# A change to a kernel

A Trainium2 kernel in raw Bass. Each change is traced through the code before it is run; then its result is given, and at the end why.

## The inputs

From the reference program:

~~~python
D_MODEL = 1024
BATCH = 1
SEQ = 256
DEPTH = 1
DEC_BATCH = 8
DEC_SEQ = 1
PAST_LEN = 2048
PAGE_SIZE = 128
N_META = 16
D_POOL = D_MODEL // 2
N_POOL_GROUPS = 4
POOL_GROUP = D_POOL // N_POOL_GROUPS
POOL_WINDOWS = (2, 4, 8, 16)
POOL_BUF = max(POOL_WINDOWS) - 1
D_CONV = D_MODEL // 2
CONV_WIDTH = 3
CONV_BUF = CONV_WIDTH - 1
D_IN_PROJ = D_POOL + 3 * D_CONV + 2 * D_MODEL
N_EXPERTS = 32
TOP_K = 4
D_FF = D_MODEL
SWIGLU_LIMIT = 7.0
SWIGLU_ALPHA = 1.702
MOE_BLOCK = 128
RMS_EPS = 1e-5
kernel_name = 'hybrid_pool_shortconv_moe_step'
_drawn_inputs = setup_inputs
def setup_inputs(seed: int = 0) -> dict:
    key = jax.random.key(seed)
    ks = jax.random.split(key, 24)
    n = jax.random.normal
    f32 = jnp.float32
    return {
        'x_prompt': n(ks[0], (BATCH, SEQ, D_MODEL), f32),
        'x_sample': n(ks[1], (DEC_BATCH, DEC_SEQ, D_MODEL), f32),
        'state_pool': n(ks[2], (DEPTH, DEC_BATCH, POOL_BUF, D_POOL), f32),
        'state_conv': n(ks[3], (DEPTH, DEC_BATCH, CONV_BUF, D_CONV), f32),
        'meta_tokens': n(ks[4], (N_META, D_MODEL), f32),
        'g_mix': 1.0 + 0.01 * n(ks[5], (DEPTH, D_MODEL), f32),
        'w_in': n(ks[6], (DEPTH, D_MODEL, D_IN_PROJ), f32) * D_MODEL ** -0.5,
        'w_pool_grp': n(ks[7], (DEPTH, N_POOL_GROUPS, POOL_GROUP, POOL_GROUP), f32) * POOL_GROUP ** -0.5,
        'pool_scale': 1.0 + 0.02 * n(ks[8], (DEPTH, D_POOL), f32),
        'w_pool_up': n(ks[9], (DEPTH, D_POOL, D_MODEL), f32) * D_POOL ** -0.5,
        'w_conv': n(ks[10], (DEPTH, CONV_WIDTH, D_CONV), f32) * CONV_WIDTH ** -0.5,
        'w_conv_out': n(ks[11], (DEPTH, D_CONV, D_MODEL), f32) * D_CONV ** -0.5,
        'w_o': n(ks[12], (DEPTH, D_MODEL, D_MODEL), f32) * D_MODEL ** -0.5,
        'g_ffn': 1.0 + 0.01 * n(ks[13], (DEPTH, D_MODEL), f32),
        'w_router': n(ks[14], (DEPTH, D_MODEL, N_EXPERTS), f32) * D_MODEL ** -0.5,
        'b_router': 0.01 * n(ks[15], (DEPTH, N_EXPERTS), f32),
        'w_gu': n(ks[16], (DEPTH, N_EXPERTS, D_MODEL, 2 * D_FF), f32) * D_MODEL ** -0.5,
        'b_gu': 0.01 * n(ks[17], (DEPTH, N_EXPERTS, 2 * D_FF), f32),
        'w_down': n(ks[18], (DEPTH, N_EXPERTS, D_FF, D_MODEL), f32) * D_FF ** -0.5,
        'b_down': 0.01 * n(ks[19], (DEPTH, N_EXPERTS, D_MODEL), f32),
        'g_final': 1.0 + 0.01 * n(ks[20], (D_MODEL,), f32),
    }
def setup_inputs(seed=0):
    import zlib
    import numpy as np
    out = dict(_drawn_inputs(seed))
    spreads = {}
    factors = {'b_gu': 8.0, 'b_down': 8.0, 'g_final': 5.868}
    for name, (base, spread) in spreads.items():
        noise = np.random.default_rng([zlib.crc32(name.encode()), seed]).standard_normal(out[name].shape)
        drawn = base * np.exp(spread * noise) if base else spread * noise
        out[name] = __import__('jax').numpy.asarray(drawn.astype(out[name].dtype))
    for name, factor in factors.items():
        out[name] = (out[name] * factor).astype(out[name].dtype)
    return out
~~~

## The kernel

This version passes the check below. Parts that the changes do not touch are left out, as marked.

~~~python
from contextlib import ExitStack
import concourse.bass as bass
from concourse import mybir
ALU = mybir.AluOpType
ACT = mybir.ActivationFunctionType
AXX = mybir.AxisListType.X
F32 = mybir.dt.float32
F32R = mybir.dt.float32r
BF16 = mybir.dt.bfloat16
I32 = mybir.dt.int32
U32 = mybir.dt.uint32
P = 128
D = 1024
KT = D // P
HALF = 512
CH = HALF // P
META, PROMPT, SAMPLE = 16, 256, 8
TOK = PROMPT + SAMPLE
COLS = META + TOK
NT = 3
WINDOWS = (2, 4, 8, 16)
PBUF, CBUF, CW = 15, 2, 3
E, TOPK = 32, 4
SLOTS = 64
ROUNDS = -(-TOK // SLOTS)
ITEMS = ROUNDS * E
LIMIT, ALPHA, EPS = 7.0, 1.702, 1e-5
PARTS_AT = (0, 32, 64)
ORDER = (2, 0, 1)
BD_AT = (32, 64, 96)
AHEAD = 6
WIN_SLOTS = 6
LAST_BANKS = (6, 0, 2)
NCHUNK = 32
# ... lines 35 to 40 stand in the diff
RANK_BANKS = (6, 4, 6)
COUNT_BANK = 7
TURN_BANKS = ((5, 6), (7, 0))
def build(nc, x_prompt, x_sample, state_pool, state_conv, meta_tokens, g_mix, w_in, w_pool_grp, pool_scale,
          w_pool_up, w_conv, w_conv_out, w_o, g_ffn, w_router, b_router, w_gu, b_gu, w_down, b_down, g_final,
          y_prompt, y_sample, new_pool_prompt, new_conv_prompt, new_pool_sample, new_conv_sample):
    with ExitStack() as ctx:
        def sb(name, shape, dt=F32):
            return ctx.enter_context(nc.sbuf_tensor(name, shape, dt))
        def sem(name):
            return ctx.enter_context(nc.semaphore(name))
        with nc.sbuf_tensor("win_low", [P, WIN_SLOTS, 2 * D], F32R) as win_low, \
                nc.sbuf_tensor("win_high", [P, 2, 2 * D], F32R) as win_high, \
                nc.sbuf_tensor("h_high", [P, KT, COLS], F32R) as h_high, \
                nc.sbuf_tensor("values", [P, 10880 - KT * COLS], F32), \
                nc.sbuf_tensor("cb_high", [P, CH, TOK], F32R) as cb_high, \
                nc.sbuf_tensor("pa_low", [P, CH, TOK], F32R) as pa_low, \
                nc.sbuf_tensor("cb_low", [P, CH, TOK], F32R) as cb_low, \
                nc.sbuf_tensor("between", [P, 14336 - 10880 - 3 * CH * TOK], F32), \
                nc.sbuf_tensor("pa_high", [P, CH, TOK], F32R) as pa_high, \
                nc.sbuf_tensor("end_of_ring", [P, 8 * 2 * D - 14336 - CH * TOK], F32), \
                nc.sbuf_tensor("h_low", [P, KT, COLS], F32R) as h_low, \
                nc.sbuf_tensor("rest_of_half", [P, CH * D - KT * COLS], F32), \
                nc.sbuf_tensor("pool_low", [P, CH, D], F32R) as pool_low:
            pass
        with nc.sbuf_tensor("first_slots", [P, 4, 2 * D], F32), \
                nc.sbuf_tensor("wo_high_1", [P, KT, HALF], F32R) as wo_high_1, \
                nc.sbuf_tensor("wo_low_1", [P, KT, HALF], F32R) as wo_low_1, \
                nc.sbuf_tensor("second_slots", [P, 7, 2 * D], F32), \
                nc.sbuf_tensor("m_low", [P, KT, PROMPT], F32R) as m_low, \
                nc.sbuf_tensor("wo_low_0", [P, KT, HALF], F32R) as wo_low_0, \
                nc.sbuf_tensor("wo_high_0", [P, KT, HALF], F32R) as wo_high_0:
            pass
        gu_ring = sb("gu_ring", [P, 2 * KT, 2 * D])
        down_ring = sb("down_ring", [P, KT, D])
        Y = sb("Y", [P, NT, D])
        with nc.sbuf_tensor("m_high", [P, 7, HALF], F32R) as m_high:
            pass
        XP = sb("XP", [P, 7, D], BF16)
        work = sb("work", [P, 2112])
        table = sb("table", [P, ITEMS + 2, 2 * NT])
        bias_gu = sb("bias_gu", [P, E, 2, CH, 2])
        ident = sb("ident", [P, P])
        slot_no = sb("slot_no", [P, 2 * SLOTS])
        pick = sb("pick", [P, NT, SLOTS], BF16)
        pick_first = sb("pick_first", [P, SLOTS])
        first_scale = sb("first_scale", [P, 1])
        pick_twice = sb("pick_twice", [P, NT, 2 * SLOTS])
        XgT = sb("XgT", [P, KT, SLOTS])
        with nc.sbuf_tensor("junk", [P, 2 * NT * P], BF16) as junk, \
                nc.sbuf_tensor("before_spread", [P, NT * P], F32) as before_spread:
            pass
        spread = sb("spread", [P, NT, P], F32R)
        spread_last = sb("spread_last", [P, NT, P], F32R)
        slot_gate = sb("slot_gate", [P, 1])
        slot_gate_last = sb("slot_gate_last", [P, 1])
        actT = sb("actT", [P, CH, 2, SLOTS])
        with nc.sbuf_tensor("rest_high", [P, HALF], F32) as rest_high, \
                nc.sbuf_tensor("rest_low", [P, HALF], F32) as rest_low:
            pass
        y_high = sb("y_high", [P, HALF], F32R)
        y_low = sb("y_low", [P, HALF], F32R)
        params = sb("params", [P, 32])
        cur = sb("cur", [P, NT])
        cur_back = sb("cur_back", [P, 2 * NT])
        stat = sb("stat", [P, 4, NT])
        more_sb = sb("more_sb", [P, 1], I32)
        PS = ctx.enter_context(nc.psum_tensor("PS", [P, 8, HALF], F32))
        hgu = work[:, 0:1024]
        sig = work[:, 1024:1536]
        act_last = work[:, HALF:2 * HALF].rearrange("p (j h s) -> p j h s", j=CH, h=2)
# ... lines 112 to 118 left out
        down_last = gu_ring[:, 0:4, :].rearrange("p s (k n) -> p (s k) n", k=2)
        g_fin_all = gu_ring[:, 4, 0:D]
# ... lines 121 to 129 left out
        mT = low[:, 14336:16384].rearrange("p (k t) -> p k t", t=PROMPT)
        mT_samp = sb("mT_samp", [P, KT, SAMPLE])
        below = sb("below", [P, P])
        bgu_rows = low[0:E, 6656:8704]
        pool_rows = low[0:SAMPLE * PBUF, 8704:9216]
        conv_rows = low[0:SAMPLE * CBUF, 9216:9728]
        param_rows = low[0:16, 9728:9856]
        g_mix_all = low[:, 15360:15360 + D]
        gffn_rows = low[0:CH, 9856:9856 + 2 * P]
# ... lines 139 to 145 stand in the diff
        br_all = sb("br_all", [P, E])
        bdown_rows = [Y[at:at + E, 2, :] for at in BD_AT]
        GT = [work[at:at + E, 1536:1536 + P] for at in BD_AT]
        rests = {(2, 0): rest_high[:], (2, 1): rest_low[:],
                 (0, 0): actT[:].rearrange("p j h s -> p (j h s)"), (0, 1): XgT[:].rearrange("p k s -> p (k s)"),
                 (1, 0): rest_high[:], (1, 1): rest_low[:]}
        early = [pick_twice[:].rearrange("p t s -> p (t s)"), before_spread[:]]
        taken = [0, 0]
        def route(where, n):
# ... lines 155 to 158 left out
        ones = sb("ones", [P, P], BF16)
        below_small = sb("below_small", [P, P], BF16)
        mask_small = sb("mask_small", [P, NT, E], BF16)
# ... lines 162 to 172 left out
        wo_half = [down_ring[:, 0:CH, :].rearrange("p a b -> p (a b)").rearrange("p (k n) -> p k n", k=KT),
# ... lines 174 to 179 left out
        pool_up = down_ring[:, CH:2 * CH, :]
# ... lines 181 to 261 left out
        pick_ready = sem("pick_ready")
        twice_ready = sem("twice_ready")
        gathered = sem("gathered")
        xg_ready = sem("xg_ready")
        spread_turned = sem("spread_turned")
        spread_ready = sem("spread_ready")
# ... lines 268 to 284 left out
        last_landed = [sem(f"last_landed{q}") for q in range(CH)]
# ... lines 286 to 303 left out
        def _(sp):
            sp.dma_start(Y[:, 0, :], x_prompt[0, 0:P, :]).then_inc(x_landed[0], 16)
            sp.dma_start(g_mix_all, g_mix.to_broadcast([P, D])).then_inc(gmix_landed, 16)
# ... lines 307 to 339 left out
            def load_down(e, h, dynamic):
# ... lines 341 to 343 left out
                sp.dma_start(down_ring[:, CH * h:CH * h + CH, :].rearrange("p j n -> p (j n)"), src
# ... lines 345 to 376 left out
            with sp.Fori(0, AHEAD) as pair:
                i = sp.snap(2 * pair + 1)
                e1 = sp.snap(2 * pair + 2)
                e2 = sp.snap(2 * pair + 3)
                e3 = sp.snap(2 * pair + 4)
# ... lines 382 to 386 left out
            with sp.Fori(0, E // 2 - 2 - AHEAD) as pair:
                i = sp.snap(2 * pair + (2 * AHEAD + 2))
                e1 = sp.snap(2 * pair + (2 * AHEAD + 3))
                e2 = sp.snap(2 * pair + (2 * AHEAD + 4))
# ... lines 391 to 397 left out
            more = sp.value_load(more_sb[0:1, 0:1], min_val=0, max_val=ROUNDS - 1)
            with sp.If(more > 0):
                with sp.Fori(0, more) as r:
                    with sp.Fori(0, E // 2) as pair:
                        e0 = sp.snap(2 * pair)
                        e1 = sp.snap(2 * pair + 1)
                        e_before = sp.snap((2 * pair + (E - 1)) % E)
                        before = sp.snap(r * E + 2 * pair + (E - 1))
# ... lines 406 to 409 left out
            sp.wait_ge(gu_used, more * (8 * E) + 8 * (E - 1))
            for q in range(CH):
                h, j = q // 2, 2 * (q % 2)
                sp.dma_start(down_last[:, 2 * q:2 * q + 2, :],
                             w_down[0, E - 1, HALF * h:HALF * h + HALF, :].rearrange("(p j) n -> p j n", j=CH
                                                                                     )[:, j:j + 2, :]
                             ).then_inc(last_landed[q], 16)
            sp.dma_start(g_fin_all, g_final.rearrange("(a n) -> a n", a=1).to_broadcast([P, D])
# ... lines 418 to 425 left out
        def _(pool):
# ... lines 427 to 429 left out
            nc.gpsimd.iota(scr_a.bitcast(I32)[:, 0:2 * SLOTS], pattern=[[0, 2], [1, SLOTS]], base=0,
# ... lines 431 to 437 left out
            nc.gpsimd.tensor_copy(slot_no[:], scr_a.bitcast(I32)[:, 0:2 * SLOTS]).then_inc(consts, 1)
# ... lines 439 to 444 left out
        def _(act):
# ... lines 446 to 453 left out
            for t in range(NT):
# ... lines 455 to 458 left out
                nc.scalar.activation(stat[rows, 2, t:t + 1], stat[rows, 0, t:t + 1], ACT.Sqrt, scale=1.0 / D,
                                     bias=eps[rows, :]).then_inc(rooted, 1)
# ... lines 461 to 488 left out
            for n, (high, turned) in enumerate(zip(h_pieces(h_high), turned_pieces())):
# ... lines 490 to 492 left out
                nc.scalar.activation(high, turned, ACT.Copy).then_inc(h_rounded, 1)
# ... lines 494 to 563 left out
            def half_squares(n, t, h):
# ... lines 565 to 569 left out
                if h:
                    act.wait_ge(squared, NT + n + 1)
                    nc.scalar.activation(stat[rows, 2, t:t + 1], stat[rows, 0, t:t + 1], ACT.Sqrt, scale=1.0 / D,
                                         bias=stat[rows, 1, t:t + 1]).then_inc(rooted, 1)
# ... lines 574 to 629 left out
            def back(i, way=spread, gate=slot_gate, bank=4):
                act.wait_ge(spread_turned, i + 1)
                nc.scalar.activation(way[:].rearrange("p t s -> p (t s)"), PS[:, bank, 0:NT * P],
                                     ACT.Copy).then_inc(spread_ready, 1)
                nc.scalar.activation(gate[:], PS[:, bank, NT * P:NT * P + 1], ACT.Copy).then_inc(spread_ready, 1)
            def high(i, gate=slot_gate, bank=4):
                act.wait_ge(down_used, 4 * i + 4)
                act.wait_ge(spread_ready, 2 * i + 2)
                nc.scalar.activation(y_high[:], PS[:, bank, :], ACT.Copy, scale=gate[:]).then_inc(high_ready, 1)
# ... lines 639 to 652 stand in the diff
                high(before)
            keep_gate(0, True)
            act.wait_ge(gt_turned, 1)
            act.wait_ge(gt_kept, 1)
            for t in range(NT):
                cols = P if t < 2 else SAMPLE
                nc.scalar.activation(GT[t][:, 0:cols], PS[0:E, 4, P * t:P * t + cols], ACT.Copy).then_inc(gt_kept, 1)
# ... lines 660 to 675 stand in the diff
        @block.tensor
        def _(pe):
            mm = nc.tensor.matmul
            pe.wait_ge(consts, 8)
            def warm(n):
                for _ in range(n):
                    mm(PS[:, 0, 0:P], ident[:], ident[:], start=True, stop=True)
            warm(WARM[0])
            for t in range(NT):
# ... lines 685 to 713 left out
            for n in range(NCHUNK):
# ... lines 715 to 723 left out
                def product(k, part, first, final):
                    w, h = parts[part]
                    return mm(PS[:, n % 4, 0:COLS - lo], w[:, k, P * (n % 2):P * (n % 2) + P], h[:, k, lo:COLS],
                              start=first, stop=final)
# ... lines 728 to 751 left out
                if n == 23:
# ... lines 753 to 755 left out
                    for g in range(CH):
                        mm(PS[:, 4 + g, 0:TOK], grp[:, g, :], pmT[:, g, :], start=True, stop=True
                           ).then_inc(grp_done, 1)
            def branch(n, m, weights, values):
                parts = tuple(zip(weights, values))
                for k in range(CH):
                    for part, (w, x) in enumerate(parts):
                        last = mm(PS[:, 4 + n % 4, 0:TOK], w[:, k, P * m:P * m + P], x[:, k, :],
# ... lines 764 to 783 left out
            def out_highs(t, h, ks=range(KT)):
                for k in ks:
                    pe.wait_ge(wo_rounded, 2 * h + k // 4 + 1)
                    pe.wait_ge(m_rounded, k + 1)
                    mm(PS[:, 2 * t + h, :], m_high_of(k)[:, t, :], wo_high[h][:, k, :], start=(k == 0), stop=False)
                    pe.wait_ge(m_split, k + 1)
                    last = mm(PS[:, 2 * t + h, :], m_low[:, k, P * t:P * t + P], wo_high[h][:, k, :],
                              start=False, stop=False)
                return last
            def out_lows(t, h, ks=range(KT)):
                for k in ks:
                    pe.wait_ge(wo_split, 2 * h + k // 4 + 1)
                    last = mm(PS[:, 2 * t + h, :], m_high_of(k)[:, t, :], wo_low[h][:, k, :], start=False,
# ... lines 797 to 812 left out
            def route_rows(t, ks=range(KT)):
                rows = P if t < 2 else SAMPLE
                for k in ks:
                    last = mm(PS[0:rows, LOGIT_BANKS[t], E * t:E * t + E], x2T[:, k, P * t:P * t + rows], wr[:, k, :],
# ... lines 817 to 819 left out
            def count(at, lhsT, t, start, stop):
                return mm(PS[:, RANK_BANKS[at] if at < NT else COUNT_BANK, E * at:E * at + E], lhsT, mask_small[:, t, :], start=start, stop=stop)
            def fill(n):
                for _ in range(n):
                    mm(PS[:, 3, :], ones[:], XP[:, 0, 0:HALF], start=True, stop=True)
# ... lines 825 to 829 left out
            for k in range(KT):
                for q in range(4):
                    last = mm(PS[32 * q:32 * q + SAMPLE, 4, 0:256], mT_samp[:, k, :],
# ... lines 833 to 860 left out
            count(2, below_small[:], 2, True, True).then_inc(ranks, 1)
# ... lines 862 to 867 left out
            count(0, ones[:], 2, True, False)
            count(0, below_small[:], 0, False, True).then_inc(ranks, 1)
            count(1, ones[:], 2, True, False)
            count(1, ones[:], 0, False, False)
# ... lines 872 to 874 left out
            def gather_parts(k, parts, first, final):
                m, q = divmod(k, 2)
                for n, (part, t) in enumerate(parts):
                    last = mm(PS[:, 5, SLOTS * k:SLOTS * k + SLOTS],
                              XP[:, part, 2 * P * m:2 * P * m + 2 * P].rearrange("t (p r) -> t r p", r=2)[:, q, :],
                              pick[:, t, :], start=(first and n == 0), stop=(final and n == len(parts) - 1))
# ... lines 881 to 887 left out
            count(1, below_small[:], 1, False, True).then_inc(ranks, 1)
            for n, t in enumerate(ORDER):
                last = count(3, ones[:], t, n == 0, n == NT - 1)
            last.then_inc(counted, 1)
            pe.wait_ge(pick_ready, 1)
            for k in range(KT):
                last = mm(PS[:, 5, SLOTS * k:SLOTS * k + SLOTS], by_row(P, 1, k), pick_first[:], start=False,
# ... lines 895 to 903 left out
            def gather():
                for k in range(KT):
                    last = gather_parts(k, ((0, 0), (2, 0), (4, 0), (1, 1), (3, 1), (5, 1), (6, 2)), True, True)
                last.then_inc(gathered, 1)
            def scatter(t, way=spread, bank=6, bias=False):
                halves = [(h, slice(SLOTS * h, SLOTS * h + SLOTS)) for h in range(2)]
                if bias:
                    for h, _ in halves:
                        mm(PS[:, bank + h, :], GT[t], bdown_rows[t][:, HALF * h:HALF * h + HALF],
                           start=True, stop=False)
                for h, rows in halves:
                    mm(PS[:, bank + h, :], way[rows, t, :], y_high[rows, :], start=not bias, stop=False)
# ... lines 916 to 927 stand in the diff
                        pe.wait_ge(gu_landed[CH * u + k // 2], landed)
# ... lines 929 to 940 stand in the diff
                    nc.tensor.transpose(PS[:, bank, P * t:P * t + P], pick_twice[:, t, :], ident[:])
                for t in range(NT):
# ... lines 943 to 949 stand in the diff
                    if landed and f % 2 == 0:
                        pe.wait_ge(landed[f // 2], 16)
                    elif not landed and f % CH == 0:
                        pe.wait_ge(down_landed[f // CH], 16 * i + 16)
                    for h in range(2):
                        last = mm(PS[SLOTS * h:SLOTS * h + SLOTS, bank, :], acts[:, f % 4, f // 4, :],
                                  weights[:, f, HALF * h:HALF * h + HALF], start=(f == 0), stop=(f == KT - 1))
                    if f % 2:
                        last.then_inc(down_used, 1)
# ... lines 959 to 965 stand in the diff
                for j in range(CH):
                    last = nc.tensor.transpose(PS[:, 2, P * j:P * j + P], by_j[:, 0, j, :], ident[:])
                last.then_inc(gate_turned, 1)
                pe.wait_ge(up_kept, i + 1)
                for j in range(CH):
                    last = nc.tensor.transpose(PS[:, 3, P * j:P * j + P], by_j[:, 1, j, :], ident[:])
                last.then_inc(up_turned, 1)
            def item(i, u, landed, before=None, two_before=None, bias=None):
                gate_up(i, u, landed, two_before, bias)
                if before is not None:
                    way_back(before)
                pe.wait_ge(pick_ready, i + 2)
                gather()
                if before is not None:
                    down(before)
                turn(i)
            gate_up(0, 0, 32, None)
            turn_gates()
            pe.wait_ge(pick_ready, 2)
            pe.wait_ge(third_part, 6)
            gather()
            turn(0)
# ... lines 988 to 1016 stand in the diff
            count = [0]
            def step(ins):
                count[0] += 1
                ins.then_inc(dve, 1)
                v.wait_ge(dve, count[0])
            def mark(ins):
                count[0] += 1
                ins.then_inc(dve, 1)
            def done():
                v.wait_ge(dve, count[0])
# ... lines 1027 to 1041 left out
            def rstd(n, tiles):
                ts(stat[:, 1, tiles], stat[:, 0, tiles], 1.0 / D, EPS, ALU.mult, ALU.add).then_inc(meaned, 1)
# ... lines 1044 to 1056 left out
            def low_half(half):
                v.wait_ge(win_rounded, half + 1)
                tt(by_chunk(win_low[:, 0, :], half), by_chunk(gu_ring[:, 0, :], half),
                   by_chunk(win_high[:, 0, :], half).bitcast(F32), ALU.subtract).then_inc(win_ready, 1)
            def low_block(b):
                v.wait_ge(win_rounded, b + 2)
                tt(win_low[:, b % WIN_SLOTS, :], gu_ring[:, b % WIN_SLOTS, :],
                   win_high[:, b % 2, :].bitcast(F32), ALU.subtract).then_inc(win_ready, 1)
            for n, (turned, high, rest) in enumerate(zip(turned_pieces(), h_pieces(h_high), h_pieces(h_low))):
                v.wait_ge(h_rounded, n + 1 if n < 4 else 6)
                tt(rest, turned, high.bitcast(F32), ALU.subtract).then_inc(h_ready, 1)
# ... lines 1068 to 1070 left out
            def up_rest(half):
                v.wait_ge(up_rounded, half + 1)
                rows = slice(2 * half, 2 * half + 2)
                tt(pool_low[:, rows, :], pool_up[:, rows, :], pool_high[:, rows, :].bitcast(F32), ALU.subtract
                   ).then_inc(up_split, 1)
            def convout_rest(half):
                v.wait_ge(convout_rounded, half + 1)
                rows = slice(2 * half, 2 * half + 2)
                tt(conv_low[:, rows, :], conv_out[:, rows, :], conv_high[:, rows, :].bitcast(F32), ALU.subtract
                   ).then_inc(convout_split, 1)
            end = META + PROMPT
            def pooling(g, w):
                src, span, bufs = uT[:, g, :], 1, [scr_a, scr_b]
                while span < w:
                    dst = bufs[0]
                    lo = 2 * span - 1
                    step(tt(dst[:, lo:end], src[:, lo:end], src[:, lo - span:end - span], ALU.add))
# ... lines 1088 to 1091 left out
                step(tt(scr_a[:, 0:SAMPLE], scr_a[:, 0:SAMPLE], uT[:, g, end:COLS], ALU.add))
# ... lines 1093 to 1095 left out
            def gated_value(c):
                v.wait_ge(z_done, 13 + c)
                tt(cvT[:, c, :], PS[:, c, 0:COLS], cT[:, c, :], ALU.mult).then_inc(cv_done, 1)
            def convolution(c):
# ... lines 1100 to 1109 left out
                tt(cbT[:, c, :], scr_a[:, 0:TOK], bT[:, c, :], ALU.mult).then_inc(cb_ready, 1)
                v.wait_ge(cb_ready, c + 1)
            for b in range(NCHUNK // 2):
# ... lines 1113 to 1132 left out
                if b == 13:
                    v.wait_ge(pa_rounded, 1)
                    tt(pa_low[:], paT, pa_high[:].bitcast(F32), ALU.subtract).then_inc(pa_split, 1)
                    up_rest(1)
                    v.wait_ge(cb_rounded, 1)
                    tt(cb_low[:], cbT, cb_high[:].bitcast(F32), ALU.subtract).then_inc(cb_split, 1)
            v.wait_ge(z_kept, 28)
            for m in range(KT):
                v.wait_ge(pooled, m + 1)
                tt(gatesT[:, m, :], PS[:, 4 + m % 4, 0:TOK], gatesT[:, m, :], ALU.mult).then_inc(gated, 1)
                if m in (1, 3):
                    convout_rest(m // 2)
            for m in range(KT):
                v.wait_ge(branches, m + 1)
                v.wait_ge(gated, m + 1)
                step(tt(scr_a[:, 0:TOK], PS[:, 4 + m % 4, 0:TOK], gatesT[:, KT + m, :], ALU.mult))
                tt(mT[:, m, :], gatesT[:, m, 0:PROMPT], scr_a[:, 0:PROMPT], ALU.add).then_inc(summed, 1)
                tt(mT_samp[:, m, :], gatesT[:, m, PROMPT:TOK], scr_a[:, PROMPT:TOK], ALU.add).then_inc(mixed, 1)
# ... lines 1151 to 1157 left out
            for r in range(1, ROUNDS):
                mark(nc.vector.memset(bounds[:, r - 1:r], float(SLOTS * r)))
# ... lines 1160 to 1162 left out
            tt(wr[:], wr[:], g_ffn_cols.unsqueeze(2).to_broadcast([P, KT, E]), ALU.mult).then_inc(wr_ready, 1)
            done()
            def wo_rest(h, j):
# ... lines 1166 to 1168 left out
                tt(wo_low[h][:, ks, :], wo_half[h][:, ks, :], wo_high[h][:, ks, :].bitcast(F32), ALU.subtract
                   ).then_inc(wo_split, 1)
            def residual(t, h):
                if t < 2:
                    v.wait_ge(wo_done, 2 * h + t + 2)
                    cols = slice(HALF * h, HALF * h + HALF)
                    tt(Y[:, t, cols], PS[:, 2 * t + h, :], Y[:, t, cols], ALU.add).then_inc(resid, 1)
                else:
                    v.wait_ge(samp_staged, 4)
                    tt(Y[0:SAMPLE, 2, :], samp_stage, Y[0:SAMPLE, 2, :], ALU.add).then_inc(resid, 1)
            def half_mean(n, t):
                rows = slice(0, P if t < 2 else SAMPLE)
                v.wait_ge(squared, NT + (1, 3, 4)[n])
                ts(stat[rows, 1, t:t + 1], stat[rows, 0, t:t + 1], 1.0 / D, EPS, ALU.mult, ALU.add).then_inc(meaned, 1)
# ... lines 1183 to 1194 left out
            def keep_third(n, t, h):
# ... lines 1196 to 1199 left out
                if t < 2:
                    tt(XP[:, 4 + t, cols], rests[(t, h)], XP[:, 2 + t, cols], ALU.subtract).then_inc(third_part, 1)
                else:
                    step(nc.vector.tensor_copy(samp_second[:, cols], XP[PARTS_AT[1]:PARTS_AT[1] + SAMPLE, 6, cols]))
                    tt(XP[PARTS_AT[2]:PARTS_AT[2] + SAMPLE, 6, cols], rests[(t, h)][rows, :], samp_second[:, cols],
                       ALU.subtract).then_inc(third_part, 1)
            def top_mask(n, t):
# ... lines 1207 to 1213 left out
                tt(mask_small[rows, t, :], others[rows, t, 0:E], logits[rows, t, 0:E], ALU.not_equal
# ... lines 1215 to 1223 left out
            def first_pick(t, n):
                v.wait_ge(ranks, n)
                if t == 2:
                    place(2)
                    return tt(pick[:, 2, :], slot_no[:, 0:SLOTS], table[:, 0, 2:3].to_broadcast([P, SLOTS]), ALU.is_equal)
                return stt(pick[:, t, :], slot_no[:, 0:SLOTS], PS[:, RANK_BANKS[t], E * t:E * t + 1],
                           mask_small[:, t, 0:1].to_broadcast([P, SLOTS]), ALU.is_equal, ALU.mult)
# ... lines 1231 to 1257 left out
            v.wait_ge(mask_ready, 2)
            first_pick(0, 2).then_inc(pick_early, 1)
            for h in range(2):
                keep_third(2 + h, 0, h)
            norm(2, 1)
            top_mask(2, 1)
            v.wait_ge(mask_ready, 3)
            tt(first_scale[:], mask_small[:, 1, 0:1], stat[:, 3, 1:2], ALU.mult).then_inc(scale_ready, 1)
            v.wait_ge(scale_ready, 1)
# ... lines 1267 to 1275 stand in the diff
            keep_rest(5, 1, 1)
            keep_gathered(1)
            place(0)
            place(1)
            def fill_slots(r):
                step(ts(table[:, E * r:E * r + E, 0:NT].rearrange("p e t -> p t e"), pos1, -1.0 - SLOTS * r, None,
                        ALU.add))
                for at in PARTS_AT[1:]:
                    mark(nc.vector.tensor_copy(table[at:at + SAMPLE, E * r:E * r + E, NT - 1],
                                               table[0:SAMPLE, E * r:E * r + E, NT - 1]))
                done()
            def make_pick(i):
                nc.vector.tensor_copy(cur[:], table[:, i, 0:NT] if type(i) is int else
                                      table[:, bass.ds(i, 1), 0:NT].rearrange("p a t -> p (a t)")
                                      ).then_inc(cur_ready, 1)
                v.wait_ge(cur_ready, i)
                v.wait_ge(gathered, i)
                tt(pick[:], slot_no[:, 0:SLOTS].unsqueeze(1).to_broadcast([P, NT, SLOTS]),
                   cur[:].unsqueeze(2).to_broadcast([P, NT, SLOTS]), ALU.is_equal).then_inc(pick_ready, 1)
            def make_twice(i):
                nc.vector.tensor_copy(cur_back[:], table[:, i, :] if type(i) is int else
                                      table[:, bass.ds(i, 1), :].rearrange("p a t -> p (a t)")
                                      ).then_inc(back_ready, 1)
                v.wait_ge(back_ready, i + 1)
                tt(pick_twice[:], slot_no[:].unsqueeze(1).to_broadcast([P, NT, 2 * SLOTS]),
                   cur_back[:, 0:NT].unsqueeze(2).to_broadcast([P, NT, 2 * SLOTS]), ALU.is_equal
                   ).then_inc(twice_ready, 1)
            make_pick(1)
# ... lines 1304 to 1306 left out
            step(tt(ex, ex, mask_small[:], ALU.mult))
# ... lines 1308 to 1310 left out
            tt(G, ex, exs.unsqueeze(2).to_broadcast([P, NT, E]), ALU.mult).then_inc(mask_ready, 1)
# ... lines 1312 to 1321 left out
            step(tt(over, bounds, most.to_broadcast([P, ROUNDS - 1]), ALU.is_lt))
# ... lines 1323 to 1326 left out
            more = v.value_load(more_sb[0:1, 0:1], min_val=0, max_val=ROUNDS - 1)
            def add_rows(i, t, bank=6):
                rows = slice(0, P if t < 2 else SAMPLE)
                v.wait_ge(scattered, 3 * i + (t + 1))
                tt(Y[rows, t, :].rearrange("p (h n) -> p h n", h=2), PS[rows, bank:bank + 2, :],
                   Y[rows, t, :].rearrange("p (h n) -> p h n", h=2), ALU.add).then_inc(added, 1)
            gate, up = hgu[:, 0:HALF], hgu[:, HALF:2 * HALF]
            def biased(b, e):
                bias = bias_gu[:, e, b, :, :].rearrange("p j h -> p (j h)") if type(e) is int else \
                    bias_gu[:, bass.ds(e, 1), b, :, :].rearrange("p a j h -> p (a j h)")
                tt(hgu[:, HALF * b:HALF * b + HALF].rearrange("p (c s) -> p c s", s=SLOTS),
                   PS[:, 2 + b, :].rearrange("p (c s) -> p c s", s=SLOTS),
                   bias.unsqueeze(2).to_broadcast([P, 8, SLOTS]), ALU.add).then_inc((g_biased, u_biased)[b], 1)
            def swiglu(i, e, acts=actT[:]):
                v.wait_ge(gate_turned, i + 1)
                v.wait_ge(up_turned, i + 1)
                biased(0, e)
                v.wait_ge(g_biased, i + 1)
                ts(gate, gate, LIMIT, None, ALU.min).then_inc(g_ready, 1)
                biased(1, e)
                v.wait_ge(u_biased, i + 1)
                ts(up, up, LIMIT, -LIMIT, ALU.min, ALU.max).then_inc(u_ready, 1)
                v.wait_ge(u_ready, i + 1)
                v.wait_ge(g_ready, i + 1)
                stt(up, up, 1.0, gate, ALU.add, ALU.mult).then_inc(gu_product, 1)
                v.wait_ge(gu_product, i + 1)
                v.wait_ge(sig_ready, i + 1)
                tt(acts.rearrange("p j h s -> p (j h s)"), up, sig, ALU.mult).then_inc(act_ready, 1)
            def low_part(i, gate=slot_gate, bank=4):
                v.wait_ge(high_ready, i + 1)
                stt(y_low[:], PS[:, bank, :], gate[:], y_high[:].bitcast(F32), ALU.mult,
                    ALU.subtract).then_inc(low_ready, 1)
            def keep_up(i, before=None):
                v.wait_ge(gu_used, 8 * i + 8)
                if before is not None:
                    v.wait_ge(act_ready, before + 1)
                nc.vector.tensor_copy(up, PS[:, 1, :]).then_inc(up_kept, 1)
            def item(i, after, before=None, e_before=0, two_before=None):
                if before is not None:
                    swiglu(before, e_before)
                if two_before is not None:
                    for t in range(NT):
                        add_rows(two_before, t)
                if before is not None:
                    make_twice(before)
                if after is not None and (type(after) is not int or after > 1):
                    make_pick(after)
                keep_up(i, before)
                if after is not None:
                    keep_gathered(after + 1)
                if after is not None and before is not None:
# ... lines 1378 to 1394 stand in the diff
            for t in range(NT):
                rows = slice(0, P if t < 2 else SAMPLE)
                v.wait_ge(squared, 3 * NT + t + 1)
                rstd(6 + t, slice(t, t + 1))
                stt(Y[rows, t, :], Y[rows, t, :], stat[rows, 3, t:t + 1], g_fin_all[rows, :], ALU.mult,
                    ALU.mult).then_inc(fin, 1)
_INS = ['x_prompt', 'x_sample', 'state_pool', 'state_conv', 'meta_tokens', 'g_mix', 'w_in', 'w_pool_grp', 'pool_scale',
        'w_pool_up', 'w_conv', 'w_conv_out', 'w_o', 'g_ffn', 'w_router', 'b_router', 'w_gu', 'b_gu', 'w_down', 'b_down',
        'g_final']
_OUTS = [((1, PROMPT, D), 'float32'), ((SAMPLE, 1, D), 'float32'), ((1, 1, PBUF, HALF), 'float32'),
# ... lines 1405 to 1422 left out
~~~

## The check

Each version is built for the chip and then run in the instruction-level simulator with its race detector on. The run must end, and the outputs must be finite and agree with the reference within bounds. A version can fail by a data race, a semaphore race, a deadlock, NaN or inf, wrong values, a read of memory that it has not written, or a refusal by the build. The simulator fills memory that was never written with NaN and refuses most reads of bytes that still belong to an earlier tile.

## Change 1, to the kernel above

~~~diff
--- before.py
+++ after.py
@@ -35,6 +35,8 @@
 WARM = (16, 2, 2, 6)
 EW = E + 8 - TOPK
 FILL = (4, 6)
+FROM = 12
+BIASES = {11: 0, 9: 1, 7: 2}
 MARK = -1e38
 GONE = -3e38
 LOGIT_BANKS = (1, 2, 4)
@@ -139,7 +141,10 @@
         grp = low[:, 14336:14848].rearrange("p (g d) -> p g d", g=CH)
         done_mark = sb("done_mark", [P, 1])
         eps = sb("eps", [P, 1])
-        samp_second = sb("samp_second", [SAMPLE, D], BF16)
+        with nc.sbuf_tensor("samp_second", [SAMPLE, D], BF16) as samp_second:
+            pass
+        XgT_even = sb("XgT_even", [P, KT, SLOTS])
+        odd_way, even_way = (spread, slot_gate), (spread_last, slot_gate_last)
         XN1 = low[:, 10880:13952].rearrange("p (t n) -> p t n", t=NT)
         samp_stage = work[0:SAMPLE, 0:D]
         wr = sb("wr", [P, KT, E])
@@ -639,14 +644,14 @@
             def sigmoid(i):
                 act.wait_ge(g_ready, i + 1)
                 nc.scalar.activation(sig, hgu[:, 0:HALF], ACT.Sigmoid, scale=ALPHA).then_inc(sig_ready, 1)
-            def keep_gate(i, first, before=0):
+            def keep_gate(i, first, before=0, turned=True):
                 if not first:
                     sigmoid(before)
                 act.wait_ge(gu_used, 8 * i + 8)
                 if not first:
                     act.wait_ge(act_ready, before + 1)
                 nc.scalar.activation(hgu[:, 0:HALF], PS[:, 0, :], ACT.Copy).then_inc(gate_kept, 1)
-                if not first:
+                if not first and turned:
                     back(before)
             def item(i, before):
                 keep_gate(i, False, before)
@@ -660,16 +665,27 @@
             item(1, 0)
             act.wait_ge(more_ready, 1)
             more = act.value_load(more_sb[0:1, 0:1], min_val=0, max_val=ROUNDS - 1)
-            with act.Fori(0, more * E + (E - 3)) as m:
+            with act.Fori(0, more * E + (E - FROM - 2)) as m:
                 item(m + 2, m + 1)
-            last, before = more * E + (E - 1), more * E + (E - 2)
-            keep_gate(last, False, before)
+            def from_end(n):
+                return more * E + (E - n)
+            def ways(n):
+                return even_way if n % 2 == 0 and n <= FROM else odd_way
+            for n in range(FROM, 1, -1):
+                i, before = from_end(n), from_end(n + 1)
+                keep_gate(i, False, before, turned=False)
+                if n == FROM:
+                    back(before)
+                back(i, *ways(n))
+                high(before, ways(n + 1)[1])
+            last, before = from_end(1), from_end(2)
+            keep_gate(last, False, before, turned=False)
+            back(last, spread, slot_gate, 5)
             sigmoid(last)
             nc.scalar.preload_act_table(ACT.Sqrt)
-            back(last, spread_last, slot_gate_last, 5)
-            high(before)
+            high(before, slot_gate_last)
             act.wait_ge(scattered, more * (3 * E) + 3 * (E - 1))
-            high(last, slot_gate_last, 5)
+            high(last, slot_gate, 5)
             for t in range(NT):
                 act.wait_ge(added, more * (3 * E) + (3 * (E - 1) + t + 2))
                 root(4 + t, t, gu_ring[0:P if t < 2 else SAMPLE, 5 + t, 0:D])
@@ -916,12 +932,12 @@
                 for h, rows in halves:
                     last = mm(PS[:, bank + h, :], way[rows, t, :], y_low[rows, :], start=False, stop=True)
                 last.then_inc(scattered, 1)
-            def scatter_item(i, t, bias=False):
+            def scatter_item(i, t, bias=False, way=spread):
                 if t == 0:
                     pe.wait_ge(low_ready, i + 1)
                 pe.wait_ge(added, 3 * i + (t + 1))
-                scatter(t, bias=bias)
-            def gate_up(i, u, landed, two_before, bias=None):
+                scatter(t, way, bias=bias)
+            def gate_up(i, u, landed, two_before, bias=None, rows=XgT, way=spread):
                 pe.wait_ge(xg_ready, i + 1)
                 for k in range(KT):
                     if k % 2 == 0:
@@ -929,12 +945,12 @@
                     w = gu_ring[:, KT * u + k, :]
                     for b in range(2):
                         for h in range(2):
-                            last = mm(PS[SLOTS * h:SLOTS * h + SLOTS, b, :], XgT[:, k, :],
+                            last = mm(PS[SLOTS * h:SLOTS * h + SLOTS, b, :], rows[:, k, :],
                                       w[:, D * b + HALF * h:D * b + HALF * h + HALF],
                                       start=(k == 0), stop=(k == KT - 1))
                     last.then_inc(gu_used, 1)
                     if two_before is not None and k in (2, 4, 6):
-                        scatter_item(two_before, k // 2 - 1, bias == k // 2 - 1)
+                        scatter_item(two_before, k // 2 - 1, bias == k // 2 - 1, way)
             def way_back(i, bank=4):
                 pe.wait_ge(twice_ready, i + 1)
                 for t in range(NT):
@@ -943,7 +959,7 @@
                     last = mm(PS[:, bank, NT * P:NT * P + 1], pick_twice[:, t, :], cur_back[:, NT + t:NT + t + 1],
                               start=(t == 0), stop=(t == NT - 1))
                 last.then_inc(spread_turned, 1)
-            def down(i, weights=down_ring, landed=None, bank=4, before=None, acts=actT[:]):
+            def down(i, weights=down_ring, landed=None, bank=4, before=None, acts=actT[:], way=spread):
                 pe.wait_ge(spread_ready, 2 * i + 2)
                 pe.wait_ge(act_ready, i + 1)
                 for f in range(KT):
@@ -959,7 +975,7 @@
                     if before is not None and f in (1, 3, 5):
                         if f == 1:
                             pe.wait_ge(low_ready, before + 1)
-                        scatter(f // 2, spread, LAST_BANKS[f // 2])
+                        scatter(f // 2, way, LAST_BANKS[f // 2])
             def turn(i):
                 pe.wait_ge(gate_kept, i + 1)
                 by_j = hgu.rearrange("s (b p j) -> s b j p", b=2, j=CH)
@@ -988,29 +1004,53 @@
             item(1, 1, 32, 0)
             pe.wait_ge(more_ready, 1)
             more = pe.value_load(more_sb[0:1, 0:1], min_val=0, max_val=ROUNDS - 1)
-            with pe.Fori(0, more * (E // 2) + (E // 2 - 3)) as pair:
+            with pe.Fori(0, more * (E // 2) + (E - FROM - 2) // 2) as pair:
                 item(2 * pair + 2, 0, 16 * pair + 48, 2 * pair + 1, 2 * pair)
                 item(2 * pair + 3, 1, 16 * pair + 48, 2 * pair + 2, 2 * pair + 1)
             def from_end(n):
                 return more * E + (E - n)
-            last, before, two_before = from_end(1), from_end(2), from_end(3)
-            landed = more * (8 * E) + (8 * E + 16)
+            def way_of(n):
+                return spread_last if n % 2 == 0 and n <= FROM else spread
+            def landed_at(n):
+                return more * (8 * E) + (32 + 16 * ((E - n) // 2))
             pe.wait_ge(gt_kept, NT + 1)
             pe.wait_ge(late_landed, 80)
-            item(from_end(4), 0, more * (8 * E) + 8 * E, from_end(5), from_end(6), bias=0)
-            item(two_before, 1, more * (8 * E) + 8 * E, from_end(4), from_end(5), bias=1)
-            item(before, 0, landed, two_before, from_end(4), bias=2)
-            gate_up(last, 1, landed, two_before)
+            i, before = from_end(FROM), from_end(FROM + 1)
+            gate_up(i, 0, landed_at(FROM), from_end(FROM + 2))
             way_back(before)
+            pe.wait_ge(pick_ready, i + 2)
+            gather()
+            pe.wait_ge(spread_ready, 2 * before + 2)
+            way_back(i)
+            pe.wait_ge(spread_ready, 2 * i + 2)
+            down(before)
+            turn(i)
+            pe.wait_ge(xg_ready, i + 2)
+            pe.wait_ge(pick_ready, i + 3)
+            gather()
+            for n in range(FROM - 1, 1, -1):
+                i = from_end(n)
+                gate_up(i, n % 2, landed_at(n), from_end(n + 2), BIASES[n] if n in BIASES else None,
+                        XgT if n % 2 else XgT_even, way_of(n + 2))
+                way_back(i)
+                if n > 2:
+                    pe.wait_ge(xg_ready, i + 2)
+                    pe.wait_ge(pick_ready, i + 3)
+                    gather()
+                pe.wait_ge(spread_ready, 2 * i + 2)
+                down(from_end(n + 1))
+                turn(i)
+            last, before, two_before = from_end(1), from_end(2), from_end(3)
+            gate_up(last, 1, landed_at(1), two_before)
+            way_back(last, 5)
             turn(last)
             down(before)
-            way_back(last, 5)
             pe.wait_ge(added, more * (3 * E) + (3 * (E - 3) + 4))
-            down(last, down_last, last_landed, 5, before, act_last)
+            down(last, down_last, last_landed, 5, before, act_last, spread_last)
             pe.wait_ge(low_ready, last + 1)
             for t in range(NT):
                 pe.wait_ge(added, more * (3 * E) + (3 * (E - 2) + t + 2))
-                scatter(t, spread_last, LAST_BANKS[t])
+                scatter(t, spread, LAST_BANKS[t])
         @block.vector
         def _(v):
             tt, ts, stt = nc.vector.tensor_tensor, nc.vector.tensor_scalar, nc.vector.scalar_tensor_tensor
@@ -1267,9 +1307,9 @@
             v.wait_ge(ranks, 3)
             stt(pick_first[:], slot_no[:, 0:SLOTS], PS[:, RANK_BANKS[1], E:E + 1],
                 first_scale[:].to_broadcast([P, SLOTS]), ALU.is_equal, ALU.mult).then_inc(pick_ready, 1)
-            def keep_gathered(count):
+            def keep_gathered(count, rows=XgT):
                 v.wait_ge(gathered, count)
-                tt(XgT[:], PS[:, 5, :].rearrange("p (k s) -> p k s", k=KT),
+                tt(rows[:], PS[:, 5, :].rearrange("p (k s) -> p k s", k=KT),
                    g_ffn_cols.unsqueeze(2).to_broadcast([P, KT, SLOTS]), ALU.mult).then_inc(xg_ready, 1)
             tt(ex, logits[:, :, 0:E], sought[:, :, 0:1].to_broadcast([P, NT, E]), ALU.subtract).then_inc(shifted, 1)
             keep_rest(4, 1, 0)
@@ -1378,17 +1418,44 @@
                     low_part(before)
             item(0, 1)
             item(1, 2, 0)
-            with v.Fori(0, more * E + (E - 3)) as m:
+            with v.Fori(0, more * E + (E - FROM - 2)) as m:
                 item(m + 2, m + 3, m + 1, (m + 1) % E, m)
-            last, before, two_before = more * E + (E - 1), more * E + (E - 2), more * E + (E - 3)
-            item(last, None, before, E - 2, two_before)
+            def from_end(n):
+                return more * E + (E - n)
+            def gate_of(n):
+                return (even_way if n % 2 == 0 and n <= FROM else odd_way)[1]
+            i, before, two_before = from_end(FROM), from_end(FROM + 1), from_end(FROM + 2)
+            swiglu(before, E - FROM - 1)
+            for t in range(NT):
+                add_rows(two_before, t)
+            make_twice(before)
+            make_pick(from_end(FROM - 1))
+            keep_up(i, before)
+            keep_gathered(i + 2)
             v.wait_ge(spread_turned, before + 1)
-            make_twice(last)
+            make_twice(i)
+            make_pick(from_end(FROM - 2))
+            low_part(before)
+            keep_gathered(i + 3, XgT_even)
+            for n in range(FROM - 1, 0, -1):
+                i, before, two_before = from_end(n), from_end(n + 1), from_end(n + 2)
+                swiglu(before, E - n - 1)
+                for t in range(NT):
+                    add_rows(two_before, t)
+                make_twice(i)
+                if n > 2:
+                    make_pick(from_end(n - 2))
+                keep_up(i, before)
+                if n > 2:
+                    keep_gathered(i + 3, XgT if n % 2 else XgT_even)
+                if n > 1:
+                    low_part(before, gate_of(n + 1))
+            last, before = from_end(1), from_end(2)
             swiglu(last, E - 1, act_last)
-            low_part(before)
+            low_part(before, slot_gate_last)
             for t in range(NT):
                 add_rows(before, t, LAST_BANKS[t])
-            low_part(last, slot_gate_last, 5)
+            low_part(last, slot_gate, 5)
             for t in range(NT):
                 add_rows(last, t, LAST_BANKS[t])
             v.wait_ge(gfin_landed, 16)
~~~

### Trace

1. The diff, in order.
   - Constants `FROM = 12` and `BIASES`.
   - `samp_second` gets a closed scope, and `XgT_even` is allocated after it.
   - ACT: the loop shortens, there are unrolled steps n = 12..2, `back` moves ahead of `high`, the ways alternate, and the last item uses `spread`/`slot_gate`.
   - PE: `scatter_item`, `gate_up` and `down` gain `way` or `rows`. The tail has `way_back(i)` before `down(i-1)`, gathers two items ahead, and puts biases at n = 11, 9, 7.
   - DVE: `keep_gathered` gains `rows`, and the tail is unrolled to match.

2. Space and alias. `samp_second` is 1024 bf16 = 2048 bytes per partition, and `XgT_even` is 8·64·4 = 2048 bytes. The total does not grow. The printed uses of `samp_second` are the DVE copy and subtract in `keep_third`. The first `XgT_even` write is a DVE instruction in the tail, behind `gathered` for item 22, so it comes far later on a chain through many semaphores. `spread_last` shares bytes with `before_spread`, an early routing buffer. Its first write is now at item 20, still after the routing and the `third_part` wait.

3. Loop boundaries with more = 0. PE runs (32-14)//2 = 9 pairs, items 2..19. ACT runs 18 trips, the last being `item(19, 18)`. DVE runs 18 trips, the last being `item(19, 20, 18, 18, 17)`. The tail starts at i = 20 on all three. Each extra round adds 32 items and 16 pairs, which is consistent.

4. Weight waits. The loop formula is 16·pair+48, which is 32+16·(i//2). `landed_at(12)` = 192 for i = 20; n = 11 gives 192 for i = 21; n = 2 gives 272; n = 1 gives 272. The old tail used 256 for items 28 and 29 and 272 for 30 and 31, the same numbers. Slot u = n % 2 matches the parity of i.

5. Gather counts. Before item 20, `xg_ready` = 21.
   - DVE `make_pick(21)` gives `pick_ready` 22. PE waits 22 and gathers to 22, and `keep_gathered(22)` fills `XgT` after `keep_up(20)` has waited `gu_used` 168. `gate_up(20)` has then finished with `XgT`.
   - `make_pick(22)` waits `gathered` 22 and gives `pick_ready` 23. PE waits `xg_ready` 22 and `pick_ready` 23, and gathers to 23. `keep_gathered(23, XgT_even)` serves item 22.
   - n = 11: `gate_up(21)` reads `XgT`. `make_pick(23)` is followed by a gather to 24 under `xg_ready` 23, kept in `XgT` after `gu_used` 176.
   - n = 10: `gate_up(22)` reads `XgT_even`, written as above.
   - n = 3: the gather of item 31 makes 32, kept in `XgT`. `gate_up(last)` reads default `XgT` behind `xg_ready` 32. Item 30 was kept at n = 4 in `XgT_even`.
   
   Bank 5 is always released by `xg_ready` before the next gather, so every row set is matched.

6. Is `pick_twice` overwritten while `way_back(i-1)` reads it? At n = 12, `v.wait_ge(spread_turned, before + 1)` precedes `make_twice(i)`. In the loop, `swiglu(i-1)` waits `gate_turned` i. `turn(i-1)` stands after `way_back(i-1)` on PE, and the Trainium skill's TensorE page states that matmuls start and complete in program order. That orders `cur_back` too.

7. Bank 4 in a middle step, i = 21.
   - `way_back(21)` overwrites what `high(19)` and `low_part(19)` read. `scatter_item(19, 0)` inside `gate_up(21)` waits `low_ready` 20, and `low_part` itself waits `high_ready` 20.
   - `down(20)` overwrites what `back(21)` reads, and PE waits `spread_ready` 44 = 2·21+2, both copies.
   - At n = 12, `way_back(20)` follows a wait for `spread_ready` 40, then `down(19)` follows 42.
   
   Every pair in this bank is ordered.

8. Way and gate buffers. Item 19 uses `spread` and 20 uses `spread_last`. `gate_up(21)` scatters 19 with `way_of(13)` = `spread`; `gate_up(22)` scatters 20 with `way_of(12)` = `spread_last`. `back(22)` writes `spread_last` after `spread_turned` 23, which is behind that scatter. The same scatter waited `low_ready` 21, so both readers of the even gate are done. ACT `high(20, even)` and DVE `low_part(20, gate_of(12))` name the same gate. `y_high` for item 20 waits `down_used` 84, behind the scatter of 19. `actT` is rewritten by `swiglu(20)` only after `turn(20)`, which follows `down(19)`.

9. Could step i stall? ACT at `back(21)` needs `way_back(21)`, which needs `make_twice(21)`. DVE reaches that after `swiglu(20)` and `add_rows(19)`. These need `sigmoid(20)`, issued earlier on ACT, and the scatters in `gate_up(21)`, which need `low_part(19)`, issued in the previous DVE step. PE's gather needs `make_pick(23)`, also ahead of `keep_gathered`. `turn(21)` needs `gate_kept` and `up_kept`, both before the waits on later PE work. `low_part(20)` needs `high(20)`, which needs `down(20)`, which needs `back(21)`. The chain is acyclic.

10. Last item.
    - `gate_up(31)` scatters 29 with `spread`, which is right for n = 3. `way_back(31, 5)` follows in bank 5, free since `xg_ready` 32; `make_twice(31)` precedes `keep_up(31)`.
    - `turn(31)` writes banks 2 and 3 before `down(30)`. `gate_kept` 32 implies `act_ready` 31, so `biased` reads for 30 are over.
    - `back(31)` writes `spread` and `slot_gate` after `spread_turned` 32, behind the scatter of 29.
    - `high(30, slot_gate_last)` needs `down(30)`, which PE issues after `turn(31)`; `sigmoid(31)` needs only that turn.
    - `down(31)` waits `spread_ready` 64, `act_ready` 32 and `added` 91 (offset one plus 90 adds), and scatters item 30 with `spread_last`.
    - `high(31)` waits `scattered` 93. The final scatter uses `spread`, and `added` 92+t frees each of `LAST_BANKS`.

11. Bias use. `gt_kept` NT+1 and `late_landed` 80 are now awaited before item 20 instead of 28. ACT fills `GT` after `keep_gate(0)`, so that count is early. Each t gets its bias exactly once. The issue point of the `late_landed` transfers is left out; if one of them stood behind `gu_used` of item 20 or later the new wait would hang, and no printed line shows that.

12. Bias index: `swiglu(19, 19)` at n = 12, then e = E-n-1 = 20 for before = 20, up to 30, then 31. The new DVE operand pair has one PSUM input and writes SBUF, which is legal.

13. Weighing: no printed fault remains. The riskiest new access is `way_back(i)` and `down(i-1)` sharing bank 4 in the new order. `pe.wait_ge(spread_ready, 2 * i + 2)` closes one side and the `low_ready` wait in `scatter_item` the other. Residual risk lies in the unseen late loads and in register use of the unrolled tail. The forecast is a pass.

Verdict before the run: it passes the check (chance of passing: 82 in 100).

### Result

The version passed the check. It also gave the right result on a Trainium2 chip.

## Why change 1 passed

A near version failed with a data race:

~~~text
PsumBankConflict: PSUM bank conflict (core 0): Activation READ(PS) and the earlier PE WRITE(PS) both use PSUM bank 4, partitions 0-31, and nothing orders them: the earlier instruction is PE instruction #3962 and engine Activation is only synchronized with PE instructions through #3955.
Prior Instruction I-3524 :  PE Matmult out=[dt.float32@PS_set+2048:[[4096, 64], [1, 512]]] in=[dt.float32@down_ring_set+3072:[[8192, 128], [1, 512]], dt.float32@actT_set+384:[[512, 128], [1, 64]]] start_tensor_calc=False stop_tensor_calc=False tile_size=(128, 64) tile_position=(0, 0) 
[cut]
~~~

From that version to this one:

~~~diff
--- before.py
+++ after.py
@@ -1023,4 +1023,5 @@
             pe.wait_ge(spread_ready, 2 * before + 2)
             way_back(i)
+            pe.wait_ge(spread_ready, 2 * i + 2)
             down(before)
             turn(i)
@@ -1037,4 +1038,5 @@
                     pe.wait_ge(pick_ready, i + 3)
                     gather()
+                pe.wait_ge(spread_ready, 2 * i + 2)
                 down(from_end(n + 1))
                 turn(i)
~~~

The tail moves `way_back(i)` ahead of the previous item's `down`, and both write PSUM bank 4. `down` itself waits for `spread_ready` only up to twice its own item plus two, and its waits on `act_ready` and `down_landed` do not cover the newer item's `back`. For `down(20)` that is 42, which says nothing about `back(21)`, the two ACT copies that read what `way_back(21)` put in bank 4. The line `pe.wait_ge(spread_ready, 2 * i + 2)` asks for 44 and holds `down(20)` until both copies are done. At the first tail step it asks for 42 before `down(19)`, whose own wait is 40.

The near version lacks exactly these two waits. Its message pairs an ACT read of bank 4 with an earlier PE matmul reading `down_ring_set+3072` and `actT_set+384`: in elements, f = 3, first half, of a `down` that uses `actT`. ACT was synchronized with PE only through #3955, likely the end of `way_back`, and #3962 lies after it. The reader is likely `back`, and the message does not say at which item.

The rule comes from the message and from the Trainium skill's PSUM page: accesses by two engines to one bank and quadrant must be ordered.

The trace in hindsight. The forecast was right. Step 7 decided it: it named bank 4, the swapped order and the wait for 44, with 40 and then 42 at the first tail step, and step 13 ranked that access riskiest. The near run confirms that this wait carries the ordering. Step 11 rested on left-out lines for the issue point of the `late_landed` transfers, and the pass settles that doubt: the earlier wait does not hang. Step 13's doubt about registers in the unrolled tail is settled too, since the version built and also ran correctly on the chip.

To carry over. When a software pipeline is reordered so that one item's matmuls fill a PSUM bank before an older item's matmuls reuse it, check that the reuse waits for the newer item's reader; the older item's own count is too low.
